# A change to a kernel

A Trainium2 kernel in Tile for eight cores. Each change is traced through the code before it is run; then its result is given, and at the end why.

## The inputs

From the reference program:

~~~python
D_MODEL = 1024
BATCH = 1
SEQ = 256
DEPTH = 2
HEAD_DIM = 64
HEADS_PER_GROUP = 4
ATTN_GROUPS = ((128, 1), (512, 4), (2048, 16))
N_GROUPS = len(ATTN_GROUPS)
ATTN_HEADS = HEADS_PER_GROUP * N_GROUPS
QKV_W = ATTN_HEADS * HEAD_DIM
ATTN_OUT_W = HEADS_PER_GROUP * HEAD_DIM
CONV_W = D_MODEL
CONV_K = 31
D_FF = 2816
ROPE_THETA = 10000.0
EPS = 1e-6
N_BRANCH = 2
N_IN = 3 * QKV_W + 2 * CONV_W + N_BRANCH * D_MODEL
SPLITS = (QKV_W, 2 * QKV_W, 3 * QKV_W, 3 * QKV_W + 2 * CONV_W)
N_MOD = 9
NEG_INF = -1e30
kernel_name = "hybrid_dilated_attn_conformer_conv_macaron"
_drawn_inputs = setup_float32
def setup_float32(seed: int = 0) -> dict:
    key = jax.random.key(0)
    ks = jax.random.split(key, 20)
    f32 = jnp.float32
    nrm = lambda k, shape, scale: (jax.random.normal(k, shape, f32) * scale)
    return {
        "x": nrm(ks[0], (BATCH, SEQ, D_MODEL), 1.0),
        "c": nrm(ks[1], (BATCH, D_MODEL), 1.0),
        "ada_w": nrm(ks[2], (DEPTH, D_MODEL, N_MOD * D_MODEL), 0.5 * D_MODEL ** -0.5),
        "ada_b": nrm(ks[3], (DEPTH, N_MOD * D_MODEL), 0.02),
        "norm_g": 1.0 + nrm(ks[4], (DEPTH, 3, D_MODEL), 0.02),
        "ffn_wg": nrm(ks[5], (DEPTH, 2, D_MODEL, D_FF), D_MODEL ** -0.5),
        "ffn_wu": nrm(ks[6], (DEPTH, 2, D_MODEL, D_FF), D_MODEL ** -0.5),
        "ffn_wd": nrm(ks[7], (DEPTH, 2, D_FF, D_MODEL), D_FF ** -0.5),
        "w_in": nrm(ks[8], (DEPTH, D_MODEL, N_IN), D_MODEL ** -0.5),
        "attn_wo": nrm(ks[9], (DEPTH, ATTN_OUT_W, D_MODEL), ATTN_OUT_W ** -0.5),
        "conv_w": nrm(ks[10], (DEPTH, CONV_K, CONV_W), CONV_K ** -0.5),
        "conv_b": nrm(ks[11], (DEPTH, CONV_W), 0.02),
        "conv_ln_g": 1.0 + nrm(ks[12], (DEPTH, CONV_W), 0.02),
        "conv_ln_b": nrm(ks[13], (DEPTH, CONV_W), 0.02),
        "conv_wo": nrm(ks[14], (DEPTH, CONV_W, D_MODEL), CONV_W ** -0.5),
        "w_out": nrm(ks[15], (DEPTH, D_MODEL, D_MODEL), D_MODEL ** -0.5),
        "final_g": 1.0 + nrm(ks[16], (D_MODEL,), 0.02),
    }
def setup_float32(seed=0):
    import zlib
    import numpy as np
    out = dict(_drawn_inputs(seed))
    spreads = {}
    factors = {'ada_b': 2.75,
     'norm_g': 7.876,
     'conv_b': 29.986,
     'conv_ln_g': 57.306,
     'conv_ln_b': 51.159,
     'final_g': 8.21}
    for name, (base, spread) in spreads.items():
        noise = np.random.default_rng([zlib.crc32(name.encode()), seed]).standard_normal(out[name].shape)
        drawn = base * np.exp(spread * noise) if base else spread * noise
        out[name] = __import__('jax').numpy.asarray(drawn.astype(out[name].dtype))
    for name, factor in factors.items():
        out[name] = (out[name] * factor).astype(out[name].dtype)
    return out
def setup_inputs():
    return {k: jnp.asarray(v).astype(jnp.bfloat16) for k, v in setup_float32(0).items()}
~~~

## The kernel

This version passes the check below. Parts that the changes do not touch are left out, as marked.

~~~python
from contextlib import ExitStack
import heapq
import numpy as np
import ml_dtypes
import concourse.bass as bass
from concourse import mybir
BF = mybir.dt.bfloat16
F32 = mybir.dt.float32
HF = mybir.dt.float16
I32 = mybir.dt.int32
ALU = mybir.AluOpType
ACTF = mybir.ActivationFunctionType
AX = mybir.AxisListType
RG = [list(range(8))]
DEPTH = 2
D = 1024
EPS = 1e-6
NCH = 2
PART_OF_GATE = (1, 2, 2)
FILL = 0.9
TC = 128
TL = 16
KT = 8
FW = [128, 128, 96]
MAGIC = 1595932672.0
RS0, RS1, RS2 = 3.1702726378772197, -2.6554011322111015, 0.663144764791419
SPLIT = {(l, i) for l in range(2) for i in range(3)} - {(0, 0)}
class Order:
    def __init__(self, slots, idle):
        self.heap, self.n, self.now = [], 0, 0.0
        self.free, self.at, self.parked = {}, {}, {}
        self.slots, self.taken, self.done, self.queue = slots, {}, {}, {}
        self.idle = idle
    def push(self, t, gen, value=None):
        self.n += 1
        heapq.heappush(self.heap, (t, self.n, gen, value))
    def spawn(self, gen, wait=0.0):
        self.push(self.now + wait, gen)
    def set(self, event):
        self.at[event] = self.now
        for gen in self.parked.pop(event, ()):
            self.push(self.now, gen)
    def hold(self, eng, time):
        self.free[eng] = max(self.now, self.free.get(eng, 0.0)) + time
    def slot_free(self, tag):
        k = self.taken.get(tag, 0) - self.slots[tag]
        return k < 0 or k in self.done.setdefault(tag, set())
    def take(self, tag):
        k = self.taken.get(tag, 0)
        self.taken[tag] = k + 1
        return k
    def give(self, tag, k):
        self.done.setdefault(tag, set()).add(k)
        while self.queue.get(tag) and self.slot_free(tag):
            self.push(self.now, self.queue[tag].pop(0), self.take(tag))
# ... lines 56 to 84 left out
def input_shard_spec():
    A = ("core_a", "core_b", "hbm")
# ... lines 87 to 100 left out
def _consts():
    ident = np.eye(128, dtype=np.float32)
# ... lines 103 to 108 left out
    hi = np.float32(ml_dtypes.bfloat16(D * EPS))
# ... lines 110 to 114 left out
    cos = np.tile(np.cos(ang), (4, 1))
    sin = np.tile(np.sin(ang), (4, 1))
# ... lines 117 to 126 left out
def kernel(tc, ins, outs):
# ... lines 128 to 135 left out
    with ExitStack() as ctx, tc.sbuf_pool(name="wts", bufs=1) as wp, tc.sbuf_pool(name="work", bufs=2) as sp, \
# ... lines 137 to 140 left out
        def W(tag, shape, dt=BF, bufs=1):
            return wp.tile(shape, dt, name=nm(tag), tag=tag, bufs=bufs)
        def S(tag, shape, dt=HF, bufs=1):
            return sp.tile(shape, dt, name=nm(tag), tag=tag, bufs=bufs)
        PB = {"A": 4, "D": 2, "M": 2}
        def P(tag, shape, dt=F32):
            return ps.tile(shape, dt, name=nm("ps" + tag), tag="ps" + tag, bufs=PB[tag])
        hist = []
        nout = [3]
        def small(o, i):
            nc.scalar.dma_start(out=o, in_=i)
        def load(o, i, paced=True):
            b = nc.sync.dma_start(out=o, in_=i)
            if paced:
                if len(hist) >= nout[0]:
                    tc.add_manual_dep(
# ... lines 157 to 161 left out
        def free(o, i):
            load(o, i, paced=False)
# ... lines 164 to 167 left out
        ident = cb[:, 0:128]
# ... lines 169 to 171 left out
        PARTS = ((0, 16), (16, 40), (40, 72))
        ada_t = {}
        def load_ada(l, part, n0, n1):
            lo, hi = PARTS[part][0] * 128, PARTS[part][1] * 128
            if (l, part) not in ada_t:
# ... lines 177 to 180 left out
        ffn_t = {}
# ... lines 182 to 210 left out
        mix_t = {}
# ... lines 212 to 256 left out
        NSEM = 2 * len(PARTS) + DEPTH * NCH * 10 + NCH + len(SPLIT) * NCH
# ... lines 258 to 260 left out
        def exchange(key, i, **pat):
            o = outT[key[1]] if key[0] == "f" else recv[key][:]
            sem = cc.sems[used[0]]
            used[0] += 1
            inc = cc.remote_dma_broadcast_einops(o, i, remote_sem=sem, **pat)
            cc.wait_inc(sem, inc, acquire=[o])
            return o
# ... lines 268 to 296 left out
        ET = mybir.EngineType
# ... lines 298 to 302 left out
        sc = W("sc", [128, 1], HF)
        nc.vector.scalar_tensor_tensor(sc[:], ct[:], 1.0, c2[:], ALU.add, ALU.mult)
        V, A_, T = nc.vector, nc.scalar, nc.tensor
        HOP = 0.13
        MM = 0.06
        SEND = 2.1
        TINY = 1.25
        od = Order(PB, None)
        xs, mod, vA, vB, diag, st = {}, {}, {}, {}, {}, {}
        def bc_t(v):
            return v.unsqueeze(2).to_broadcast([128, KT, TL])
        def warm():
            gap = yield ("gap",)
            n = min(int((gap - 0.35) * FILL / 0.24), 12)
            if n > 0 and od.slot_free("A") and not od.queue.get("A"):
                k = od.take("A")
                t = P("A", [128, 512])
                for _ in range(n):
                    T.matmul(t[:], lhsT=ident_h[:], rhs=wrm[:], start=True, stop=True)
                od.give("A", k)
# ... lines 323 to 340 left out
        def ada(l, part, early=None):
            n0, n1 = PARTS[part]
            n = n1 - n0
            k = yield ("slot", "A")
            pt = P("A", [128, n])
            w = ada_t[l, part]
            for t in range(n):
                T.matmul(pt[:, t:t + 1], lhsT=w[:, t * 128:(t + 1) * 128], rhs=sc[:], start=True, stop=True)
            yield ("pe", 0.026 * n, HOP)
            loc = S(f"adl{part}", [128, n], F32)
            V.tensor_copy(loc[:], pt[:])
            od.give("A", k)
            yield ("dve", 0.1, HOP)
            exchange(("ada", part), loc[:], repeat="R p f -> S p R f")
            yield (None, 0.0, TINY)
            yield ("on", ("vA", l))
            red = S(f"adr{part}", [128, n], F32)
            V.tensor_reduce(red[:], recv["ada", part][:].rearrange("p r t -> p t r"), AX.X, ALU.add)
            yield ("dve", 0.3, HOP)
            m = S(f"mod{part}", [128, n], F32, bufs=2)
            V.tensor_tensor(m[:], red[:], vA[l][:, n0:n1], ALU.add)
            yield ("dve", 0.1, HOP)
            for j in range(n0 // 8, n1 // 8):
                src = m[:, j * 8 - n0:j * 8 - n0 + 8]
                i, kind = j // 3, j % 3
                if kind == 0:
                    mod[l, i, "B"] = src
                elif kind == 1:
                    a = S(f"A{i}", [128, KT], F32, bufs=2)
                    V.scalar_tensor_tensor(a[:], src, 1.0, vA[l][:, 72 + i * 8:80 + i * 8], ALU.add, ALU.mult)
                    mod[l, i, "A"] = a[:]
                else:
                    a = S(f"G{i}", [128, KT], F32, bufs=2)
                    V.tensor_scalar(a[:], src, 0.5 if i == 1 else 8.0, None, ALU.mult)
                    mod[l, i, "G"] = a[:]
            yield ("dve", 0.08 * (n // 8), HOP)
            od.set(("mod", l, part))
        def vecs(l):
            k = yield ("slot", "M")
            pa = P("M", [128, 96], BF)
            T.transpose(pa[:], vec_t[l][0][:], ident[0:96, 0:96])
            yield ("pe", 0.1, HOP)
            a = W("vA", [128, 96], F32, bufs=2)
            V.tensor_copy(a[:, 0:72], pa[:, 0:72])
            V.tensor_scalar(a[:, 72:96], pa[:, 72:96], 32.0 * RS2, None, ALU.mult)
            vA[l] = a
            od.give("M", k)
            od.set(("vA", l))
            yield ("dve", 0.2, 0.0)
        def vecs2(l):
            k = yield ("slot", "M")
            pb = P("M", [128, 41], BF)
            T.transpose(pb[:], vec_t[l][1][:], ident[0:41, 0:41])
            yield ("pe", 0.1, HOP)
            hb = W("vH", [128, 41], F32, bufs=2)
            V.tensor_scalar(hb[:], pb[:], 0.5, None, ALU.mult)
            od.give("M", k)
            vB[l] = hb
            diag[l] = W("diag", [128, 31, 128], bufs=2)
            yield ("dve", 0.1, HOP)
            for j in range(31):
                V.tensor_scalar(diag[l][:, j, :], ident, vB[l][:, j:j + 1], None, ALU.mult)
                yield ("dve", 0.09, 0.12)
            od.set(("diag", l))
        def msq(c):
            sq = S(f"sq{c}", [128, KT, TL], BF)
            A_.activation(sq[:], xs[c][:], ACTF.Square)
            yield ("act", 0.2, HOP)
            k = yield ("slot", "M")
            ms = P("M", [128, TL])
            T.matmul(ms[:], lhsT=epsr, rhs=ones_bf[0:2, 0:TL], start=True, stop=False)
            for j in range(KT):
                T.matmul(ms[:], lhsT=ones_bf[:], rhs=sq[:, j, :], start=False, stop=j == KT - 1)
            yield ("pe", 0.2, HOP)
            return ms, k
        def keep(c, s):
            q = S(f"qi{c}", [128, TL], F32)
            V.reciprocal(q[:], s)
            st["s", c], st["q", c] = s, q[:]
        def norm(l, i, c):
# ... lines 421 to 430 left out
            h = S(f"hl{c}", [128, KT, TL])
            V.tensor_tensor(h[:], h1[:], bc_t(mod[l, i, "B"]), ALU.add)
            yield ("dve", 0.2, HOP)
            exchange(("h", c), h[:], repeat="R p k t -> S p R k t")
            keep(c, r)
            od.spawn(prep(l, i, c))
            yield (None, 0.0, SEND)
        def after_norm(l, i):
            return (l, i + 1) if i < 2 else (l + 1, 0)
        def prep(l, i, c):
            n = after_norm(l, i)
            if n not in SPLIT:
                return
            yield ("on", ("mod",) + n)
            yield ("on", ("mod", l, PART_OF_GATE[i]))
            As = S(f"As{c}", [128, KT, TL], F32)
            V.tensor_tensor(As[:], bc_t(mod[n + ("A",)]), st["s", c].unsqueeze(1).to_broadcast([128, KT, TL]), ALU.mult)
            yield ("dve", 0.2, HOP)
            GAs = S(f"GAs{c}", [128, KT, TL], F32)
            V.tensor_tensor(GAs[:], As[:], bc_t(mod[l, i, "G"]), ALU.mult)
            yield ("dve", 0.2, HOP)
            xAs = S(f"xAs{c}", [128, KT, TL], F32)
            V.tensor_tensor(xAs[:], As[:], xs[c][:], ALU.mult)
            yield ("dve", 0.2, HOP)
            st["GAs", c], st["xAs", c] = GAs, xAs
            od.set(("prep", l, i, c))
        def rescale(l, i, c):
            ms, k = yield from msq(c)
            v, s, q = ms[:], st["s", c], st["q", c]
            y0 = S(f"ry{c}", [128, TL], I32)
            V.tensor_scalar(y0[:], v.bitcast(I32), -0.5, MAGIC, ALU.mult, ALU.add)
            y = y0[:].bitcast(F32)
            yield ("dve", 0.08, HOP)
            t = S(f"rt_{c}", [128, TL], F32)
            V.tensor_tensor(t[:], y, v, ALU.mult)
            od.give("M", k)
            yq = S(f"ryq{c}", [128, TL], F32)
            V.tensor_tensor(yq[:], y, q, ALU.mult)
            yield ("dve", 0.1, HOP)
            a = S(f"ra{c}", [128, TL], F32)
            V.tensor_tensor(a[:], t[:], y, ALU.mult)
            ts = S(f"rs{c}", [128, TL], F32)
            V.scalar_tensor_tensor(ts[:], t[:], RS2 * RS2, s, ALU.mult, ALU.mult)
            yield ("dve", 0.1, HOP)
            b = S(f"rb{c}", [128, TL], F32)
            V.scalar_tensor_tensor(b[:], a[:], RS1, a[:], ALU.add, ALU.mult)
            yield ("dve", 0.08, HOP)
            pk = S(f"pk{c}", [128, 24], F32)
            V.scalar_tensor_tensor(pk[:, 0:16], b[:], RS0, yq[:], ALU.add, ALU.mult)
            V.scalar_tensor_tensor(pk[:, 16:24].bitcast(HF), b[:], RS0, ts[:], ALU.add, ALU.mult)
            yield ("dve", 0.12, HOP)
            exchange(("n", c), pk[:], repeat="R p f -> S p R f")
            z = S(f"rz{c}", [128, TL], F32, bufs=2)
            V.scalar_tensor_tensor(z[:], b[:], RS0, y, ALU.add, ALU.mult)
            keep(c, z[:])
            yield (None, 0.0, TINY)
            od.set(("rho", l, i, c))
            yield ("dve", 0.2, 0.0)
            yield from prep(l, i, c)
        def rho(c, n):
            return recv["n", c][:, :, 0:TL].unsqueeze(1).to_broadcast([128, n, 8, TL])
        def irho(c):
            return recv["n", c][0:1, :, 16:24].bitcast(HF)
        def tok(x):
            return x.rearrange("p n (r t) -> p n r t", t=TL)
        row = {}
        def rows(l, i, ws):
            yield ("on", ("mod", l, i))
            n = ws[0][:].shape[2]
            b = S("rowB", [128, KT], bufs=2)
            V.tensor_copy(b[:], mod[l, i, "B"])
            rw = S(f"row{n}", [1, len(ws), n])
            row[l, i] = rw
            yield ("dve", 0.06, HOP)
            g = 512 // n
            for j0 in range(0, len(ws), g):
                part = ws[j0:j0 + g]
                k = yield ("slot", "M")
                t = P("M", [128, 512])
                for j, w in enumerate(part):
                    for kk in range(KT):
                        T.matmul(t[0:1, j * n:(j + 1) * n], lhsT=b[:, kk:kk + 1], rhs=w[:, kk, :],
                                 start=j == 0 and kk == 0, stop=j == len(part) - 1 and kk == KT - 1)
                    yield ("pe", KT * MM * n / 128, 0.0)
                yield (None, 0.0, HOP)
                A_.copy(rw[0:1, j0:j0 + len(part), :], t[0:1, 0:len(part) * n].rearrange("p (j n) -> p j n", n=n))
                od.give("M", k)
                yield ("act", 0.2 + len(part) * n / 960, HOP)
            od.set(("row", l, i))
        def final(c):
            yield ("on", ("diag", DEPTH - 1))
            fg = S(f"fg{c}", [128, KT], F32)
            V.tensor_scalar(fg[:], vB[DEPTH - 1][:, 33:41], 64.0 * RS2, None, ALU.mult)
            xa = S(f"xa{c}", [128, KT, TL], F32)
            V.tensor_tensor(xa[:], xs[c][:], bc_t(fg[:]), ALU.mult)
            od.hold("dve", 0.3)
            ms, k = yield from msq(c)
            r = yield from rsqrt(ms[:], TL, f"n{c}")
            od.give("M", k)
            h = S(f"hf{c}", [128, KT, TL])
            V.tensor_tensor(h[:], xa[:], r.unsqueeze(1).to_broadcast([128, KT, TL]), ALU.mult)
            yield ("dve", 0.2, HOP)
            k = yield ("slot", "M")
            fp = P("M", [128, 128], HF)
            T.transpose(fp[:], h[:].rearrange("p k t -> p (k t)"), ident_h[:])
            yield ("pe", 0.1, HOP)
            fl = S(f"fl{c}", [128, 128], BF)
            A_.copy(fl[:], fp[:])
            od.give("M", k)
            yield ("act", 0.16, HOP)
            fo = exchange(("f", c), fl[:], repeat="R (k t) d -> S (R t) k d", sizes=dict(k=KT, t=TL))
            nc.sync.dma_start(out=out[0, c * TC:(c + 1) * TC, :], in_=fo.rearrange("p k d -> p (k d)"))
        def send_partial(Dp, ks, c):
            snd = S(f"snd{c}", [128, 8, KT, TL])
            v = snd[:].rearrange("p s d t -> p d s t")
            for h, eng in enumerate((A_.copy, V.tensor_copy)):
                eng(v[:, 4 * h:4 * h + 4], Dp[h][:].rearrange("p d (s t) -> p d s t", t=TL))
                od.give("D", ks[h])
            od.hold("act", 0.48)
            yield ("dve", 0.6, HOP)
            exchange(("r", c), snd[:], rearrange="R p S k t -> S p R k t")
            yield (None, 0.0, SEND)
        def update(l, i, c):
            rcv = recv["r", c]
            yield ("on", ("mod", l, PART_OF_GATE[i]))
            k = yield ("slot", "M")
            yield from warm()
            sm = P("M", [128, KT, TL])
            for r in range(8):
# ... lines 560 to 575 left out
            xn = S(f"x{c}", [128, KT, TL], F32, bufs=2)
            V.tensor_tensor(xn[:], t[:], xs[c][:], ALU.add)
            xs[c] = xn
            if n in SPLIT:
                exchange(("h", c), h[:], repeat="R p k t -> S p R k t")
                od.hold("dve", 0.2)
                yield (None, 0.0, HOP)
                od.spawn(rescale(*n, c), 0.2)
                yield (None, 0.0, SEND)
            else:
                yield ("dve", 0.2, HOP)
        def swish(l, i, z, k, f, fw, a, c, event):
            n = (l, 2 * i)
            if n in SPLIT:
                yield ("on", ("row",) + n)
                yield ("on", ("rho",) + n + (c,))
                for j in range(2):
                    T.matmul(z[0:fw, j, :], lhsT=row[n][0:1, j, f * 128:f * 128 + fw], rhs=irho(c), start=False, stop=j == 1)
                yield ("pe", 2 * MM, HOP)
                gu = S(f"gu{c}", [128, 2, TC], F32, bufs=2)
                V.tensor_tensor(tok(gu[0:fw]), tok(z[0:fw]), rho(c, 2)[0:fw], ALU.mult)
                od.give("A", k)
                yield ("dve", 0.33, HOP)
                m = S(f"gm{c}", [128, TC], F32, bufs=2)
                V.scalar_tensor_tensor(m[0:fw], gu[0:fw, 0, :], 1.0 / 32, gu[0:fw, 1, :], ALU.mult, ALU.mult)
                od.hold("dve", 0.2)
                th = S(f"th{c}", [128, TC], F32, bufs=2)
                A_.activation(th[0:fw], gu[0:fw, 0, :], ACTF.Tanh, scale=0.5)
                yield ("act", 0.2, HOP)
                V.scalar_tensor_tensor(a[0:fw, f, :], th[0:fw], 1.0, m[0:fw], ALU.add, ALU.mult)
            else:
                th = S(f"th{c}", [128, TC], F32, bufs=2)
                A_.activation(th[0:fw], z[0:fw, 0, :], ACTF.Tanh, scale=0.5)
                yield ("act", 0.2, HOP)
                b = S(f"sg{c}", [128, TC], F32, bufs=2)
                V.scalar_tensor_tensor(b[0:fw], th[0:fw], 1.0, z[0:fw, 0, :], ALU.add, ALU.mult)
                yield ("dve", 0.2, HOP)
                V.scalar_tensor_tensor(a[0:fw, f, :], b[0:fw], 1.0 / 32, z[0:fw, 1, :], ALU.mult, ALU.mult)
                od.give("A", k)
            yield ("dve", 0.2, HOP)
            od.set(event)
        def ffn(l, i, c):
            wg, wu, wd = ffn_t[l, i]
            hT = recv["h", c]
            a = S(f"act{c}", [128, 3, TC])
            split = (l, 2 * i) in SPLIT
            for f, fw in enumerate(FW):
                k = yield ("slot", "A")
                yield from warm()
                z = P("A", [128, 2, TC])
                for j, w in enumerate((wg, wu)):
                    for kk in range(KT):
                        T.matmul(z[0:fw, j, :], lhsT=w[:, kk, f * 128:f * 128 + fw], rhs=hT[:, :, kk, :],
                                 start=j == 0 and kk == 0, stop=j == 1 and kk == KT - 1 and not split)
                yield ("pe", 16 * MM, 0.0)
                od.spawn(swish(l, i, z, k, f, fw, a, c, ("act", l, i, c, f)), 0.0 if split else HOP)
            ks = []
            for _ in range(2):
                ks.append((yield ("slot", "D")))
            Dp = [P("D", [128, 4, TC]) for _ in range(2)]
            for f, fw in enumerate(FW):
                yield ("on", ("act", l, i, c, f))
                for d in range(KT):
                    T.matmul(Dp[d // 4][:, d % 4, :], lhsT=wd[0:fw, f, d * 128:(d + 1) * 128], rhs=a[0:fw, f, :],
                             start=f == 0 and d % 4 == 0, stop=f == 2 and d % 4 == 3)
                yield ("pe", 8 * MM, 0.0)
            yield (None, 0.0, HOP)
            yield from send_partial(Dp, ks, c)
        MIXED = ("q", "k", "g", "a", "v", "ga", "gc")
        def proj(z, ws, l, hT):
            for j, n in enumerate(ws):
                for k in range(KT):
                    T.matmul(z[:, j, :], lhsT=mix_t[l][n][:, k, :], rhs=hT[:, :, k, :], start=j == 0 and k == 0,
                             stop=(l, 1) not in SPLIT and j == len(ws) - 1 and k == KT - 1)
        def shift(z, ws, l, c):
            if (l, 1) in SPLIT:
                yield ("on", ("row", l, 1))
                yield ("on", ("rho", l, 1, c))
                for j, n in enumerate(ws):
                    T.matmul(z[:, j, :], lhsT=row[l, 1][0:1, MIXED.index(n), :], rhs=irho(c),
                             start=False, stop=j == len(ws) - 1)
                yield ("pe", len(ws) * MM, HOP)
            else:
                yield (None, 0.0, HOP)
        def conv(l, c):
            w, cbuf, hT = mix_t[l], st[l]["cbuf"], recv["h", c]
            k = yield ("slot", "A")
            zc = P("A", [128, 2, TC])
            proj(zc, ("a", "g"), l, hT)
            yield ("pe", 16 * MM, 0.0)
            yield from shift(zc, ("a", "g"), l, c)
            if (l, 1) in SPLIT:
                ag = S(f"gu{c}", [128, 2, TC], F32, bufs=2)
                V.tensor_tensor(tok(ag[:]), tok(zc[:]), rho(c, 2), ALU.mult)
                od.give("A", k)
                yield ("dve", 0.33, HOP)
            else:
                ag = zc
            th = S(f"cth{c}", [128, TC], F32)
            A_.activation(th[:], ag[:, 1, :], ACTF.Tanh, scale=0.5)
            yield ("act", 0.16, HOP)
            V.scalar_tensor_tensor(cbuf[:, 30 + c * TC:30 + (c + 1) * TC], th[:], 1.0, ag[:, 0, :], ALU.add, ALU.mult)
            if (l, 1) not in SPLIT:
                od.give("A", k)
            yield ("dve", 0.2, HOP)
            od.set(("cbuf", l, c))
            yield ("on", ("cbuf", l, 0))
            yield ("on", ("diag", l))
            k = yield ("slot", "A")
            cp = P("A", [128, TC])
# ... lines 686 to 692 left out
            yb = S(f"yb{c}", [128, TC])
            A_.activation(yb[:], cp[:], ACTF.Identity, accum_out=sl[:, 0:1])
            yq = S(f"yq{c}", [128, TC], F32)
            A_.activation(yq[:], cp[:], ACTF.Square, accum_out=sl[:, 1:2])
            od.give("A", k)
            yield ("act", 0.5, HOP)
            exchange(("st", c), sl[:], repeat="R p f -> S p R f")
            yield (None, 0.0, TINY)
            sm = S(f"lns{c}", [128, 2], F32)
            V.tensor_reduce(sm[:], recv["st", c][:].rearrange("p r t -> p t r"), AX.X, ALU.add)
            yield ("dve", 0.09, HOP)
            nq = S(f"lnq{c}", [128, 1], F32)
# ... lines 705 to 731 left out
            th = S(f"lnt{c}", [128, TC], F32)
            A_.activation(th[:], zh[:], ACTF.Tanh)
            yield ("act", 0.2, HOP)
            s = S(f"lno{c}", [128, TC])
            V.scalar_tensor_tensor(s[:], th[:], 1.0, zh[:], ALU.add, ALU.mult)
            yield ("dve", 0.2, HOP)
            exchange(("s", c), s[:], repeat="R p f -> S p R f")
            yield (None, 0.0, SEND)
            od.set(("s", l, c))
        def gates(l, c):
            w, hT = mix_t[l], recv["h", c]
            k = yield ("slot", "A")
            z = P("A", [128, 2, TC])
            proj(z, ("ga", "gc"), l, hT)
            yield ("pe", 16 * MM, 0.0)
            yield from shift(z, ("ga", "gc"), l, c)
            tg = S(f"tg{c}", [128, 2, TC], F32)
            if (l, 1) in SPLIT:
                V.tensor_tensor(tok(tg[:]), tok(z[:]), rho(c, 2), ALU.mult)
                od.give("A", k)
                yield ("dve", 0.33, HOP)
                A_.activation(tg[:], tg[:], ACTF.Tanh, scale=0.5)
            else:
                A_.activation(tg[:], z[:], ACTF.Tanh, scale=0.5)
                od.give("A", k)
            yield ("act", 0.26, HOP)
            st["tg", c] = tg
            od.set(("tg", l, c))
        def coef(l, c, ml):
            sel = recv["ml", c][:, 0:6, :].rearrange("p (g e) v -> p g e v", e=2)[:, :, bass.ds(par, 1), :].rearrange(
                "p g e v -> p g (e v)")
            M = S(f"aM{c}", [128, 2], F32)
            V.tensor_reduce(M[:], sel[:, :, 0:2].rearrange("p g v -> p v g"), AX.X, ALU.max)
            yield ("dve", 0.08, HOP)
            dm = S(f"adm{c}", [128, 4, 2], F32)
            V.tensor_tensor(dm[:, 0:3, :], sel[:, :, 0:2], M[:].unsqueeze(1).to_broadcast([128, 3, 2]), ALU.subtract)
            V.tensor_tensor(dm[:, 3, :], ml[:, 0:2], M[:], ALU.subtract)
            yield ("dve", 0.15, HOP)
            ew = S(f"aew{c}", [128, 4, 2], F32)
            A_.activation(ew[:], dm[:], ACTF.Exp, scale=0.125)
            yield ("act", 0.1, HOP)
            lw = S(f"alw{c}", [128, 3, 2], F32)
            V.tensor_tensor(lw[:], ew[:, 0:3, :], sel[:, :, 2:4], ALU.mult)
            yield ("dve", 0.08, HOP)
            Z = S(f"aZ{c}", [128, 2], F32)
            V.tensor_reduce(Z[:], lw[:].rearrange("p g v -> p v g"), AX.X, ALU.add)
            yield ("dve", 0.08, HOP)
            rz = S(f"arz{c}", [128, 2], F32)
            V.reciprocal(rz[:], Z[:])
            yield ("dve", 0.08, HOP)
            cf = S(f"acf{c}", [128, 2], F32)
            V.tensor_tensor(cf[:], rz[:], ew[:, 3, :], ALU.mult)
            yield ("dve", 0.08, HOP)
            st["cf", c] = cf
            od.set(("cf", l, c))
        def mix(l, c):
            w, hT = mix_t[l], recv["h", c]
            if c == 0:
                cbuf = S("cbuf", [128, 30 + 256])
                V.memset(cbuf[:, 0:30], 0.0)
                st[l] = dict(cbuf=cbuf, kT=S("kT", [128, 256]), v=S("v", [128, 2, 128]))
            kT, v, qz, nk = st[l]["kT"], st[l]["v"], qzs[c], c + 1
            k = yield ("slot", "A")
            yield from warm()
            split = (l, 1) in SPLIT
            if split and c == 0:
                od.spawn(rows(l, 1, [w[n] for n in MIXED]))
            z = P("A", [128, 2, TC])
            proj(z, "qk", l, hT)
            yield ("pe", 16 * MM, 0.0)
            od.spawn(conv(l, c))
            yield from shift(z, "qk", l, c)
            qk = S(f"qk{c}", [128, 2, 2, TC])
            tb = rope[:].rearrange("p (s t) -> p s t", s=2)[:, :, c * TC:(c + 1) * TC]
            if split:
                rt = S(f"gu{c}", [128, 2, TC], F32, bufs=2)
                V.tensor_tensor(tok(rt[:]), tok(tb), rho(c, 2), ALU.mult)
                od.hold("dve", 0.33)
                tb = rt[:]
            for s_ in range(2):
                V.tensor_tensor(qk[:, s_], z[:], tb[:, s_].unsqueeze(1).to_broadcast([128, 2, TC]), ALU.mult)
            od.give("A", k)
            yield ("dve", 0.67, 0.0)
            k = yield ("slot", "A")
            zv = P("A", [128, 1, TC])
            proj(zv, "v", l, hT)
            yield ("pe", 8 * MM, 0.0)
            yield from shift(zv, "v", l, c)
            km = yield ("slot", "M")
            rp = P("M", [128, 2, TC])
            T.matmul(rp[:], lhsT=ident, rhs=qk[:, 0], start=True, stop=False)
            T.matmul(rp[:], lhsT=pm, rhs=qk[:, 1], start=False, stop=True)
            yield ("pe", 4 * MM, 0.0)
            vT = S(f"vT{c}", [128, TC])
            if split:
                V.tensor_tensor(tok(vT[:].unsqueeze(1)), tok(zv[:]), rho(c, 1), ALU.mult)
                od.hold("dve", 0.2)
            else:
                A_.copy(vT[:], zv[:, 0, :])
                od.hold("act", 0.16)
            od.give("A", k)
            for h in range(2):
                A_.copy(qz[h * 64:(h + 1) * 64, h, :], rp[h * 64:(h + 1) * 64, 0, :])
            A_.copy(kT[:, c * TC:(c + 1) * TC], rp[:, 1, :])
            od.give("M", km)
            yield ("act", 0.48, HOP)
            od.set(("k", l, c))
            yield ("on", ("k", l, 0))
            ks = yield ("slot", "A")
            sc_ = P("A", [128, 2, nk * TC])
            mk = masks[:, 0:128] if c == 0 else masks[:, 128:384]
            for h in range(2):
                T.matmul(sc_[:, h, :], lhsT=ident, rhs=mk, start=True, stop=False)
                T.matmul(sc_[:, h, :], lhsT=qz[:, h, :], rhs=kT[:, 0:nk * TC], start=False, stop=True)
            yield ("pe", 4 * nk * MM, HOP)
# ... lines 847 to 854 left out
            for h in range(2):
                A_.activation(pr[:, h, :], sc_[:, h, :], ACTF.Exp, scale=0.125, bias=nb[:, h:h + 1],
                              accum_out=ml[:, 2 + h:3 + h])
            od.give("A", ks)
            yield ("act", 0.5 + 0.2 * nk, HOP)
            exchange(("ml", c), ml[:], repeat="R p f -> S p R f")
            od.spawn(coef(l, c, ml), TINY)
            k = yield ("slot", "M")
            vp = P("M", [128, TC], HF)
            T.transpose(vp[:], vT[:], ident_h[:])
            yield ("pe", MM, 0.0)
            pT = S(f"pT{c}", [128, 2, nk, TC])
            ka = []
# ... lines 868 to 897 left out
            T.transpose(op[:], o[:].rearrange("p h e -> p (h e)"), ident_h[:])
            yield ("pe", 0.1, HOP)
            oo = S(f"aoT{c}", [128, TC])
            A_.copy(oo[:], op[:])
            od.give("M", k)
            yield ("act", 0.16, HOP)
            exchange(("o", c), oo[:], repeat="R p f -> S p R f")
            yield (None, 0.0, SEND)
            yield ("on", ("s", l, c))
            yield ("on", ("tg", l, c))
            k = yield ("slot", "A")
            yield from warm()
            yp = P("A", [128, 2, TC])
            oT, sT, tg = recv["o", c], recv["s", c], st["tg", c]
            for r in range(6):
                T.matmul(yp[:, 0, :], lhsT=w["awo"][:, r % 2, :], rhs=oT[:, r, :], start=r == 0, stop=r == 5)
            for r in range(8):
                T.matmul(yp[:, 1, :], lhsT=w["cwo"][:, r, :], rhs=sT[:, r, :], start=r == 0, stop=r == 7)
            yield ("pe", 14 * MM, HOP)
            y2 = S(f"gu{c}", [128, 2, TC], F32, bufs=2)
            for j in range(2):
                V.scalar_tensor_tensor(y2[:, j, :], tg[:, j, :], 1.0, yp[:, j, :], ALU.add, ALU.mult)
            od.give("A", k)
            yield ("dve", 0.4, HOP)
            y = S(f"y{c}", [128, TC])
            V.tensor_tensor(y[:], y2[:, 0, :], y2[:, 1, :], ALU.add)
            yield ("dve", 0.2, HOP)
            ks = []
# ... lines 926 to 947 left out
        def begin():
# ... lines 949 to 960 left out
            for c in range(NCH):
                od.spawn(chunk(c), 6.0 * c)
        def after(event, gen, wait=0.0):
            yield ("on", event)
            yield (None, 0.0, wait)
            yield from gen
        od.spawn(begin())
        od.spawn(after(("act", 0, 0, 0, 2), ada(0, 1)))
        od.spawn(after(("ffn", 0, 0, 0), vecs2(0), 0.8))
        od.spawn(after(("cbuf", 0, 1), ada(0, 2)))
        for l, i, e in ((0, 2, ("mixed", 0, 0)), (1, 0, ("ffn", 0, 2, 0)), (1, 2, ("mixed", 1, 0))):
            if (l, i) in SPLIT:
                od.spawn(after(e, rows(l, i, ffn_t[l, i // 2][0:2])))
        for l in range(1, DEPTH):
            od.spawn(after(("mixed", l - 1, 0), vecs(l), 0.3))
            od.spawn(after(("mixed", l - 1, 0), vecs2(l), 0.6))
            od.spawn(after(("mixed", l - 1, 1), ada(l, 0)))
            od.spawn(after(("ffn", l - 1, 2, 0), ada(l, 1)))
            od.spawn(after(("ffn", l - 1, 2, 1), ada(l, 2)))
        od.run()
~~~

## The check

Each version is built for the chip and then run in the instruction-level simulator with its race detector on. The run must end, and the outputs must be finite and agree with the reference within bounds. A version can fail by a data race, a semaphore race, a deadlock, NaN or inf, wrong values, a read of memory that it has not written, or a refusal by the build. The simulator fills memory that was never written with NaN and refuses most reads of bytes that still belong to an earlier tile. Tile gives a tile its slot at its first write; tiles of one tag take their slots in the order in which the code first writes them, while other ready work may be reordered; a deadlock over slots is found when the kernel is built. The race detector takes semaphore waits and drains, with what follows from them, as order. Queue order serves between TensorE's matmuls and transposes, except in the row-tile case below; on another engine it does not order a compute instruction's write after an earlier compute instruction's read, whatever the distance. It also counts as data races, when nothing orders them, two engines on one PSUM bank and 32-partition quadrant, reads included; two matmuls from different row tiles of one tiling mode into one bank and quadrant; and two Pool instructions in which different Q7 cores both read or both write the same 16 partitions, the cores being counted from each operand's start partition. A wait on an engine's compute instruction covers its earlier compute instructions. Most reads of SBUF or PSUM bytes last written under another tensor's name are refused, padding included.

## Change 1, to the kernel above

~~~diff
--- before.py
+++ after.py
@@ -305,8 +305,9 @@
         V, A_, T = nc.vector, nc.scalar, nc.tensor
         HOP = 0.13
         MM = 0.06
-        SEND = 2.1
-        TINY = 1.25
+        GEN = 0.73
+        SEND = 1.2
+        TINY = 0.6
         od = Order(PB, None)
         xs, mod, vA, vB, diag, st = {}, {}, {}, {}, {}, {}
         def bc_t(v):
@@ -352,7 +353,7 @@
             od.give("A", k)
             yield ("dve", 0.1, HOP)
             exchange(("ada", part), loc[:], repeat="R p f -> S p R f")
-            yield (None, 0.0, TINY)
+            yield ("pool", GEN, TINY)
             yield ("on", ("vA", l))
             red = S(f"adr{part}", [128, n], F32)
             V.tensor_reduce(red[:], recv["ada", part][:].rearrange("p r t -> p t r"), AX.X, ALU.add)
@@ -399,8 +400,8 @@
             diag[l] = W("diag", [128, 31, 128], bufs=2)
             yield ("dve", 0.1, HOP)
             for j in range(31):
-                V.tensor_scalar(diag[l][:, j, :], ident, vB[l][:, j:j + 1], None, ALU.mult)
-                yield ("dve", 0.09, 0.12)
+                A_.activation(diag[l][:, j, :], ident, ACTF.Copy, scale=vB[l][:, j:j + 1])
+                yield ("act", 0.2, 0.1)
             od.set(("diag", l))
         def msq(c):
             sq = S(f"sq{c}", [128, KT, TL], BF)
@@ -434,7 +435,7 @@
             exchange(("h", c), h[:], repeat="R p k t -> S p R k t")
             keep(c, r)
             od.spawn(prep(l, i, c))
-            yield (None, 0.0, SEND)
+            yield ("pool", GEN, SEND)
         def after_norm(l, i):
             return (l, i + 1) if i < 2 else (l + 1, 0)
         def prep(l, i, c):
@@ -483,7 +484,7 @@
             z = S(f"rz{c}", [128, TL], F32, bufs=2)
             V.scalar_tensor_tensor(z[:], b[:], RS0, y, ALU.add, ALU.mult)
             keep(c, z[:])
-            yield (None, 0.0, TINY)
+            yield ("pool", GEN, TINY)
             od.set(("rho", l, i, c))
             yield ("dve", 0.2, 0.0)
             yield from prep(l, i, c)
@@ -493,30 +494,62 @@
             return recv["n", c][0:1, :, 16:24].bitcast(HF)
         def tok(x):
             return x.rearrange("p n (r t) -> p n r t", t=TL)
-        row = {}
+        row, col = {}, {}
+        def shift_of(l, i):
+            b = S("rowB", [128, KT], bufs=2)
+            V.tensor_copy(b[:], mod[l, i, "B"])
+            od.hold("dve", 0.06)
+            return b
         def rows(l, i, ws):
             yield ("on", ("mod", l, i))
-            n = ws[0][:].shape[2]
-            b = S("rowB", [128, KT], bufs=2)
-            V.tensor_copy(b[:], mod[l, i, "B"])
-            rw = S(f"row{n}", [1, len(ws), n])
+            b = shift_of(l, i)
+            rw = S("rowqk", [1, len(ws), 128])
             row[l, i] = rw
-            yield ("dve", 0.06, HOP)
-            g = 512 // n
-            for j0 in range(0, len(ws), g):
-                part = ws[j0:j0 + g]
-                k = yield ("slot", "M")
-                t = P("M", [128, 512])
-                for j, w in enumerate(part):
-                    for kk in range(KT):
-                        T.matmul(t[0:1, j * n:(j + 1) * n], lhsT=b[:, kk:kk + 1], rhs=w[:, kk, :],
-                                 start=j == 0 and kk == 0, stop=j == len(part) - 1 and kk == KT - 1)
-                    yield ("pe", KT * MM * n / 128, 0.0)
-                yield (None, 0.0, HOP)
-                A_.copy(rw[0:1, j0:j0 + len(part), :], t[0:1, 0:len(part) * n].rearrange("p (j n) -> p j n", n=n))
-                od.give("M", k)
-                yield ("act", 0.2 + len(part) * n / 960, HOP)
+            yield (None, 0.0, 0.06 + HOP)
+            k = yield ("slot", "M")
+            t = P("M", [128, 512])
+            for j, w in enumerate(ws):
+                for kk in range(KT):
+                    T.matmul(t[0:1, j * 128:(j + 1) * 128], lhsT=b[:, kk:kk + 1], rhs=w[:, kk, :],
+                             start=j == 0 and kk == 0, stop=j == len(ws) - 1 and kk == KT - 1)
+                yield ("pe", KT * MM, 0.0)
+            yield (None, 0.0, HOP)
+            A_.copy(rw[:], t[0:1, 0:len(ws) * 128].rearrange("p (j n) -> p j n", n=128))
+            od.give("M", k)
+            yield ("act", 0.2 + len(ws) * 0.13, HOP)
             od.set(("row", l, i))
+        def cols(l, i, ws):
+            yield ("on", ("mod", l, i))
+            b = shift_of(l, i)
+            yield (None, 0.0, 0.06 + HOP)
+            k = yield ("slot", "M")
+            t = P("M", [128, len(ws)])
+            for j, (w, fw) in enumerate(ws):
+                for kk in range(KT):
+                    T.matmul(t[0:fw, j:j + 1], lhsT=w(kk), rhs=b[:, kk:kk + 1], start=kk == 0, stop=kk == KT - 1)
+                yield ("pe", KT * 0.026, 0.0)
+            yield (None, 0.0, HOP)
+            n = len(ws)
+            full = [j for j in range(n) if ws[j][1] == 128]
+            bc = S(f"bc{n}", [128, 3, n], F32, bufs=2)
+            for v, f in enumerate((1.0, 0.5, 1.0 / 32)):
+                for lo, hi, p in ((0, len(full), 128), (len(full), n, ws[-1][1])):
+                    if hi > lo:
+                        V.tensor_scalar(bc[0:p, v, lo:hi], t[0:p, lo:hi], f, None, ALU.mult)
+            od.give("M", k)
+            yield ("dve", 0.3, HOP)
+            col[l, i] = bc
+            od.set(("col", l, i))
+        def ffn_cols(l, i):
+            wg, wu, _ = ffn_t[l, i]
+            return [((lambda kk, w=w, f=f, fw=fw: w[:, kk, f * 128:f * 128 + fw]), fw)
+                    for f, fw in enumerate(FW) for w in (wg, wu)]
+        def shifts(l, i):
+            if i == 1:
+                yield from rows(l, 1, [mix_t[l][n] for n in "qk"])
+                yield from cols(l, 1, [((lambda kk, n=n: mix_t[l][n][:, kk, :]), 128) for n in MIXED])
+            else:
+                yield from cols(l, i, ffn_cols(l, i // 2))
         def final(c):
             yield ("on", ("diag", DEPTH - 1))
             fg = S(f"fg{c}", [128, KT], F32)
@@ -549,7 +582,7 @@
             od.hold("act", 0.48)
             yield ("dve", 0.6, HOP)
             exchange(("r", c), snd[:], rearrange="R p S k t -> S p R k t")
-            yield (None, 0.0, SEND)
+            yield ("pool", GEN, SEND)
         def update(l, i, c):
             rcv = recv["r", c]
             yield ("on", ("mod", l, PART_OF_GATE[i]))
@@ -579,29 +612,32 @@
             if n in SPLIT:
                 exchange(("h", c), h[:], repeat="R p k t -> S p R k t")
                 od.hold("dve", 0.2)
+                od.spawn(rescale(*n, c), 0.2 + HOP)
+                if c == 0:
+                    od.spawn(shifts(*n))
                 yield (None, 0.0, HOP)
-                od.spawn(rescale(*n, c), 0.2)
-                yield (None, 0.0, SEND)
+                yield ("pool", GEN, SEND)
             else:
                 yield ("dve", 0.2, HOP)
         def swish(l, i, z, k, f, fw, a, c, event):
             n = (l, 2 * i)
             if n in SPLIT:
-                yield ("on", ("row",) + n)
                 yield ("on", ("rho",) + n + (c,))
-                for j in range(2):
-                    T.matmul(z[0:fw, j, :], lhsT=row[n][0:1, j, f * 128:f * 128 + fw], rhs=irho(c), start=False, stop=j == 1)
-                yield ("pe", 2 * MM, HOP)
                 gu = S(f"gu{c}", [128, 2, TC], F32, bufs=2)
                 V.tensor_tensor(tok(gu[0:fw]), tok(z[0:fw]), rho(c, 2)[0:fw], ALU.mult)
                 od.give("A", k)
                 yield ("dve", 0.33, HOP)
-                m = S(f"gm{c}", [128, TC], F32, bufs=2)
-                V.scalar_tensor_tensor(m[0:fw], gu[0:fw, 0, :], 1.0 / 32, gu[0:fw, 1, :], ALU.mult, ALU.mult)
-                od.hold("dve", 0.2)
+                yield ("on", ("col",) + n)
+                bc = col[n]
+                gp = S(f"gp{c}", [128, TC], F32)
+                A_.activation(gp[0:fw], gu[0:fw, 0, :], ACTF.Identity, scale=1.0 / 32, bias=bc[0:fw, 2, 2 * f:2 * f + 1])
                 th = S(f"th{c}", [128, TC], F32, bufs=2)
-                A_.activation(th[0:fw], gu[0:fw, 0, :], ACTF.Tanh, scale=0.5)
-                yield ("act", 0.2, HOP)
+                A_.activation(th[0:fw], gu[0:fw, 0, :], ACTF.Tanh, scale=0.5, bias=bc[0:fw, 1, 2 * f:2 * f + 1])
+                od.hold("act", 0.4)
+                yield (None, 0.0, 0.2 + HOP)
+                m = S(f"gm{c}", [128, TC], F32)
+                V.scalar_tensor_tensor(m[0:fw], gu[0:fw, 1, :], bc[0:fw, 0, 2 * f + 1:2 * f + 2], gp[0:fw], ALU.add, ALU.mult)
+                yield ("dve", 0.2, HOP)
                 V.scalar_tensor_tensor(a[0:fw, f, :], th[0:fw], 1.0, m[0:fw], ALU.add, ALU.mult)
             else:
                 th = S(f"th{c}", [128, TC], F32, bufs=2)
@@ -618,7 +654,6 @@
             wg, wu, wd = ffn_t[l, i]
             hT = recv["h", c]
             a = S(f"act{c}", [128, 3, TC])
-            split = (l, 2 * i) in SPLIT
             for f, fw in enumerate(FW):
                 k = yield ("slot", "A")
                 yield from warm()
@@ -626,9 +661,9 @@
                 for j, w in enumerate((wg, wu)):
                     for kk in range(KT):
                         T.matmul(z[0:fw, j, :], lhsT=w[:, kk, f * 128:f * 128 + fw], rhs=hT[:, :, kk, :],
-                                 start=j == 0 and kk == 0, stop=j == 1 and kk == KT - 1 and not split)
+                                 start=j == 0 and kk == 0, stop=j == 1 and kk == KT - 1)
                 yield ("pe", 16 * MM, 0.0)
-                od.spawn(swish(l, i, z, k, f, fw, a, c, ("act", l, i, c, f)), 0.0 if split else HOP)
+                od.spawn(swish(l, i, z, k, f, fw, a, c, ("act", l, i, c, f)), HOP)
             ks = []
             for _ in range(2):
                 ks.append((yield ("slot", "D")))
@@ -641,40 +676,41 @@
                 yield ("pe", 8 * MM, 0.0)
             yield (None, 0.0, HOP)
             yield from send_partial(Dp, ks, c)
-        MIXED = ("q", "k", "g", "a", "v", "ga", "gc")
-        def proj(z, ws, l, hT):
+        MIXED = ("v", "g", "a", "ga", "gc")
+        def proj(z, ws, l, hT, shifted=True):
             for j, n in enumerate(ws):
                 for k in range(KT):
                     T.matmul(z[:, j, :], lhsT=mix_t[l][n][:, k, :], rhs=hT[:, :, k, :], start=j == 0 and k == 0,
-                             stop=(l, 1) not in SPLIT and j == len(ws) - 1 and k == KT - 1)
-        def shift(z, ws, l, c):
-            if (l, 1) in SPLIT:
-                yield ("on", ("row", l, 1))
-                yield ("on", ("rho", l, 1, c))
-                for j, n in enumerate(ws):
-                    T.matmul(z[:, j, :], lhsT=row[l, 1][0:1, MIXED.index(n), :], rhs=irho(c),
-                             start=False, stop=j == len(ws) - 1)
-                yield ("pe", len(ws) * MM, HOP)
-            else:
-                yield (None, 0.0, HOP)
+                             stop=shifted and j == len(ws) - 1 and k == KT - 1)
+        def col1(l, n, v=0):
+            j = MIXED.index(n)
+            return col[l, 1][:, v, j:j + 1]
         def conv(l, c):
             w, cbuf, hT = mix_t[l], st[l]["cbuf"], recv["h", c]
             k = yield ("slot", "A")
             zc = P("A", [128, 2, TC])
-            proj(zc, ("a", "g"), l, hT)
-            yield ("pe", 16 * MM, 0.0)
-            yield from shift(zc, ("a", "g"), l, c)
+            proj(zc, "ag", l, hT)
+            yield ("pe", 16 * MM, HOP)
+            th = S(f"cth{c}", [128, TC], F32)
             if (l, 1) in SPLIT:
+                yield ("on", ("rho", l, 1, c))
                 ag = S(f"gu{c}", [128, 2, TC], F32, bufs=2)
                 V.tensor_tensor(tok(ag[:]), tok(zc[:]), rho(c, 2), ALU.mult)
                 od.give("A", k)
                 yield ("dve", 0.33, HOP)
+                yield ("on", ("col", l, 1))
+                ap = S(f"gp{c}", [128, TC], F32)
+                A_.activation(th[:], ag[:, 1, :], ACTF.Tanh, scale=0.5, bias=col1(l, "g", 1))
+                od.hold("act", 0.2)
+                V.tensor_scalar(ap[:], ag[:, 0, :], col1(l, "a"), None, ALU.add)
+                od.hold("dve", 0.2)
+                yield (None, 0.0, 0.2 + HOP)
+                a = ap[:]
             else:
-                ag = zc
-            th = S(f"cth{c}", [128, TC], F32)
-            A_.activation(th[:], ag[:, 1, :], ACTF.Tanh, scale=0.5)
-            yield ("act", 0.16, HOP)
-            V.scalar_tensor_tensor(cbuf[:, 30 + c * TC:30 + (c + 1) * TC], th[:], 1.0, ag[:, 0, :], ALU.add, ALU.mult)
+                A_.activation(th[:], zc[:, 1, :], ACTF.Tanh, scale=0.5)
+                yield ("act", 0.16, HOP)
+                a = zc[:, 0, :]
+            V.scalar_tensor_tensor(cbuf[:, 30 + c * TC:30 + (c + 1) * TC], th[:], 1.0, a, ALU.add, ALU.mult)
             if (l, 1) not in SPLIT:
                 od.give("A", k)
             yield ("dve", 0.2, HOP)
@@ -697,7 +733,7 @@
             od.give("A", k)
             yield ("act", 0.5, HOP)
             exchange(("st", c), sl[:], repeat="R p f -> S p R f")
-            yield (None, 0.0, TINY)
+            yield ("pool", GEN, TINY)
             sm = S(f"lns{c}", [128, 2], F32)
             V.tensor_reduce(sm[:], recv["st", c][:].rearrange("p r t -> p t r"), AX.X, ALU.add)
             yield ("dve", 0.09, HOP)
@@ -736,21 +772,21 @@
             V.scalar_tensor_tensor(s[:], th[:], 1.0, zh[:], ALU.add, ALU.mult)
             yield ("dve", 0.2, HOP)
             exchange(("s", c), s[:], repeat="R p f -> S p R f")
-            yield (None, 0.0, SEND)
+            yield ("pool", GEN, SEND)
             od.set(("s", l, c))
         def gates(l, c):
             w, hT = mix_t[l], recv["h", c]
             k = yield ("slot", "A")
             z = P("A", [128, 2, TC])
             proj(z, ("ga", "gc"), l, hT)
-            yield ("pe", 16 * MM, 0.0)
-            yield from shift(z, ("ga", "gc"), l, c)
+            yield ("pe", 16 * MM, HOP)
             tg = S(f"tg{c}", [128, 2, TC], F32)
             if (l, 1) in SPLIT:
                 V.tensor_tensor(tok(tg[:]), tok(z[:]), rho(c, 2), ALU.mult)
                 od.give("A", k)
                 yield ("dve", 0.33, HOP)
-                A_.activation(tg[:], tg[:], ACTF.Tanh, scale=0.5)
+                for j, n in enumerate(("ga", "gc")):
+                    A_.activation(tg[:, j, :], tg[:, j, :], ACTF.Tanh, scale=0.5, bias=col1(l, n, 1))
             else:
                 A_.activation(tg[:], z[:], ACTF.Tanh, scale=0.5)
                 od.give("A", k)
@@ -794,13 +830,18 @@
             k = yield ("slot", "A")
             yield from warm()
             split = (l, 1) in SPLIT
-            if split and c == 0:
-                od.spawn(rows(l, 1, [w[n] for n in MIXED]))
             z = P("A", [128, 2, TC])
-            proj(z, "qk", l, hT)
+            proj(z, "qk", l, hT, not split)
             yield ("pe", 16 * MM, 0.0)
             od.spawn(conv(l, c))
-            yield from shift(z, "qk", l, c)
+            if split:
+                yield ("on", ("row", l, 1))
+                yield ("on", ("rho", l, 1, c))
+                for j in range(2):
+                    T.matmul(z[:, j, :], lhsT=row[l, 1][0:1, j, :], rhs=irho(c), start=False, stop=j == 1)
+                yield ("pe", 2 * MM, HOP)
+            else:
+                yield (None, 0.0, HOP)
             qk = S(f"qk{c}", [128, 2, 2, TC])
             tb = rope[:].rearrange("p (s t) -> p s t", s=2)[:, :, c * TC:(c + 1) * TC]
             if split:
@@ -816,7 +857,6 @@
             zv = P("A", [128, 1, TC])
             proj(zv, "v", l, hT)
             yield ("pe", 8 * MM, 0.0)
-            yield from shift(zv, "v", l, c)
             km = yield ("slot", "M")
             rp = P("M", [128, 2, TC])
             T.matmul(rp[:], lhsT=ident, rhs=qk[:, 0], start=True, stop=False)
@@ -824,7 +864,8 @@
             yield ("pe", 4 * MM, 0.0)
             vT = S(f"vT{c}", [128, TC])
             if split:
-                V.tensor_tensor(tok(vT[:].unsqueeze(1)), tok(zv[:]), rho(c, 1), ALU.mult)
+                vr = S(f"vr{c}", [128, 1, TC], F32)
+                V.tensor_tensor(tok(vr[:]), tok(zv[:]), rho(c, 1), ALU.mult)
                 od.hold("dve", 0.2)
             else:
                 A_.copy(vT[:], zv[:, 0, :])
@@ -835,6 +876,10 @@
             A_.copy(kT[:, c * TC:(c + 1) * TC], rp[:, 1, :])
             od.give("M", km)
             yield ("act", 0.48, HOP)
+            if split:
+                yield ("on", ("col", l, 1))
+                A_.activation(vT[:], vr[:, 0, :], ACTF.Identity, bias=col1(l, "v"))
+                od.hold("act", 0.2)
             od.set(("k", l, c))
             yield ("on", ("k", l, 0))
             ks = yield ("slot", "A")
@@ -858,7 +903,8 @@
             od.give("A", ks)
             yield ("act", 0.5 + 0.2 * nk, HOP)
             exchange(("ml", c), ml[:], repeat="R p f -> S p R f")
-            od.spawn(coef(l, c, ml), TINY)
+            od.hold("pool", GEN)
+            od.spawn(coef(l, c, ml), GEN + TINY)
             k = yield ("slot", "M")
             vp = P("M", [128, TC], HF)
             T.transpose(vp[:], vT[:], ident_h[:])
@@ -902,7 +948,7 @@
             od.give("M", k)
             yield ("act", 0.16, HOP)
             exchange(("o", c), oo[:], repeat="R p f -> S p R f")
-            yield (None, 0.0, SEND)
+            yield ("pool", GEN, SEND)
             yield ("on", ("s", l, c))
             yield ("on", ("tg", l, c))
             k = yield ("slot", "A")
@@ -968,9 +1014,6 @@
         od.spawn(after(("act", 0, 0, 0, 2), ada(0, 1)))
         od.spawn(after(("ffn", 0, 0, 0), vecs2(0), 0.8))
         od.spawn(after(("cbuf", 0, 1), ada(0, 2)))
-        for l, i, e in ((0, 2, ("mixed", 0, 0)), (1, 0, ("ffn", 0, 2, 0)), (1, 2, ("mixed", 1, 0))):
-            if (l, i) in SPLIT:
-                od.spawn(after(e, rows(l, i, ffn_t[l, i // 2][0:2])))
         for l in range(1, DEPTH):
             od.spawn(after(("mixed", l - 1, 0), vecs(l), 0.3))
             od.spawn(after(("mixed", l - 1, 0), vecs2(l), 0.6))
~~~

### Trace

1. Hunks in order:
   - New constant `GEN` and new values of `SEND`, `TINY`; the exchange yields become `("pool", GEN, ...)`. Emission timing only.
   - `diag` built by ScalarE: `A_.activation(diag[l][:, j, :], ident, ACTF.Copy, scale=...)`.
   - `rows` reduced to q and k (tag `rowqk`, one M bank). New `shift_of` (tag `rowB`), `cols` (one M bank, tags `bc6`/`bc5`, [128,3,n]), `ffn_cols`, `shifts`.
   - `update` spawns `rescale` earlier and `shifts(*n)` for c == 0; the spawn loop at the end goes.
   - `swish`: no row matmuls; adds `gp{c}`; `gm{c}` gets one buffer.
   - `ffn`: `stop` at the last matmul. `proj` gains `shifted`; `shift` is deleted.
   - `conv`, `gates`, `mix` take the shift as a per-partition bias; new tag `vr{c}`.

2. Algebra: does dropping the `irho` matmuls keep the value? Formerly (z + row·irho)·rho. `rho` is z'/s with z' = poly·y, and `irho` is poly·t·RS2²·s with t = y·v, so the product is z'²·v·RS2². With z' ≈ 1/(RS2·√v) that is 1. The bias is therefore plain `mod[l, i, "B"]` times W, which is what `cols` computes. In `swish`: `th` = tanh(0.5·gu0 + 0.5·Bg), from v = 1. `gp` = gu0/32 + Bg/32, from v = 2. `m` = (gu1 + Bu)·gp, from v = 0; then (th + 1)·m. This matches the former formula.

3. Indices. `ffn_cols` runs f outer, (wg, wu) inner: widths 128,128,128,128,96,96, so gate is column 2f and up 2f+1, as `bc[0:fw, 2, 2 * f:2 * f + 1]` and `bc[0:fw, 0, 2 * f + 1:2 * f + 2]` read. Lambda defaults bind w, f, fw per item. For the mixer, `MIXED.index(n)` in `col1` uses the list that built `cols`. In `proj(zc, "ag", ...)` the characters give a in half 0 and g in half 1, as before.

4. Unwritten bytes in `cols`? For n = 6, `full` = [0,1,2,3]; loops read t[0:128, 0:4] and t[0:96, 4:6]. PSUM rows 96..127 of columns 4 and 5 are unwritten and unread. `bc` rows 96..127 there are also unwritten; f = 2 reads only 0:96. For n = 5 the second range is 5:5 and is skipped.

5. Accumulation in `cols`. Each column j has `start=kk == 0`, eight matmuls, then the next column. The next start clears bits over the bank, not data, by the Trainium skill's PSUM page; column j-1 has finished all eight by then. Columns of other owners lie in other banks. In `rows`, start occurs once; column block j = 1 finds clear bits, overwrites at kk = 0, then adds. Both hold.

6. q/k group: `proj(z, "qk", l, hT, not split)` leaves stop False, then j = 0 and j = 1 add with stop at j = 1. The waits on `("row", l, 1)` and `("rho", l, 1, c)` stand inline. `row[l, 1][0:1, j, :]` order is q, k, from `for n in "qk"`.

7. Removed waits. `shift` carried row and rho waits for conv, gates, v and qk. conv waits rho before `tok(zc[:])` and col before `col1`. In `mix`, v follows the inline rho wait, and `vT` waits col. `gates` now has neither wait: it reads `rho(c, 2)` and `col[l, 1]` directly. Could it be emitted early? Its spawn is in a left-out line. In the left-out parts of `mix` after `od.set(("k", l, c))`, or of `conv` after cbuf, both events have passed. Printed lines do not show an early spawn, so no failure follows here; this is an open risk.

8. Who writes `mod` before `shift_of`? `yield ("on", ("mod", l, i))`: part 1 holds j = 2..4 (G0, B1, A1), part 2 holds B2, part 0 holds B0. All cover the B read. `ffn_t` entries existed at set-up, since the removed loop indexed them there. `mix_t[l]` is filled in left-out lines.

9. Slots in emission: do four A holders starve the shift? `rows`, `cols` and `rescale` take M only, and `rows` and `cols` await no event while holding it. `ada` needs A, but `prep` waits `("mod",) + n` before h goes out, ahead of any z of that sublayer. The M holder `rows` gives before `cols` takes. No ring.

10. Tile slots with one `gp{c}` and one `gm{c}`. Suppose col comes late: gu0, gu1, gu2 are emitted, then gp0, th0, gp1, th1, gp2, th2, then m0, a0, m1, and so on. gu2 (two buffers) waits for m0; gp1 waits for m0; th2 waits for a0; m1 waits for a0. m0 needs gu0, gp0 and `bc`, none of them behind gu2. z2's bank is held by gu2, yet `cols` uses M. Ready work may pass the blocked writes, so the chain unwinds: m0, a0, gp1, gu2. In the mixer, gu takes ag, then rt: two buffers; y2 comes after all their readers are emitted. `bc6` has three users on two buffers; its third write awaits swish readers of (0,2), which depend on nothing in (1,2).

11. Operand legality. ScalarE takes scale or bias as [128,1] pointers, fp32 here, by the skill's ScalarE page. `ident` and `diag` are SBUF. `V.tensor_scalar(ap[:], ..., col1(l, "a"), None, ALU.add)` has an fp32 pointer. The stt producing `m` has two SBUF inputs starting at partition 0. `cols` reads one PSUM tensor per DVE instruction. Matmul with `rhs=b[:, kk:kk + 1]`, one column, has the shape that `ada` uses, and fp16 against the weights occurs in `proj`.

12. Cross-core reuse of `recv["n", c]`: each remaining read (gu, ag, rt, vr, tg, irho) feeds the partial sums sent in `("r", c)`, which every core needs before its next `n`. No new reader stands outside that chain. The exchange count is unchanged, so `NSEM` still fits.

13. Space: gp adds 1 KiB over both chunks, vr 1 KiB, bc little; gm loses 1 KiB and the rows shrink from about 3.2 KB to 512 B. The sum falls.

14. Scheduler: `hold` takes any engine name; how `run` treats "pool" is left out, but `free.get(eng, 0.0)` needs no entry.

15. Weighing: no fault is certain. The riskiest new access is the read of `rho` and `col1` in `gates`, closed only if its spawn follows the col wait in `mix` or `conv`. The riskiest shown one is `bc`, closed by `yield ("on", ("col",) + n)`. The forecast is that the version passes.

Verdict before the run: it passes the check (chance of passing: 82 in 100).

### Result

The version deadlocked.

~~~text
concourse.bass_interp.DeadlockException: Deadlock detected!
Tile gm0_375_1722 (needed by I-1723, InstTensorScalarPtr from kernel.py::639) is waiting for a slot of tag 'gm0' of pool 'work' (bufs=1); all of that tag's slots are held by gm0_366_1697.
Tile gp0_378_1730 (needed by I-1731, InstActivation from kernel.py::633) is waiting for a slot of tag 'gp0' of pool 'work' (bufs=1); all of that tag's slots are held by gp0_372_1707.
If the tiles on a line above must be live at the same time, raise bufs= for their tag or give some of them another tag.
Core 0, ins I-1724, InstTensorScalarPtr from kernel.py::641 deadlocked waiting for instruction I-1723, InstTensorScalarPtr from kernel.py::639 to start in instruction I-1724
Core 0, ins I-1726, InstTensorTensor from kernel.py::454 deadlocked waiting for instruction I-1724, InstTensorScalarPtr from kernel.py::641 to start in instruction I-1726
Core 0, ins I-1728, InstTensorScalarPtr from kernel.py::462 deadlocked waiting for instruction I-1726, InstTensorTensor from kernel.py::454 to start in instruction I-1728
Core 0, ins I-1733, InstActivation from kernel.py::635 deadlocked waiting for instruction I-1731, InstActivation from kernel.py::633 to start in instruction I-1733
Core 0, ins I-1734, InstTensorScalarPtr from kernel.py::641 deadlocked waiting for instruction I-1723, InstTensorScalarPtr from kernel.py::639 to complete in instruction I-1734
Core 0, ins I-1734, InstTensorScalarPtr from kernel.py::641 deadlocked waiting for instruction I-1728, InstTensorScalarPtr from kernel.py::462 to start in instruction I-1734
Core 0, ins I-1735, InstActivation from kernel.py::403 deadlocked waiting for instruction I-1733, InstActivation from kernel.py::635 to start in instruction I-1735
Core 0, ins I-1737, InstTensorScalarPtr from kernel.py::639 deadlocked waiting for instruction I-1731, InstActivation from kernel.py::633 to complete in instruction I-1737
[cut]
~~~

## Trying a fix

The message's line 639 writes `m` and 641 writes `a`. `gm0_375_1722` needs the one slot that `gm0_366_1697` holds until its reader I-1724 has run; I-1724 stands behind I-1723 on VectorE and cannot start. gp0_378_1730 waits likewise for gp0_372_1707, whose reader is I-1723. The rest is cut. The change gave `gm{c}` one buffer and put `yield ("dve", 0.2, HOP)` between `m` and `a`, while `m` is reached by a plain wait of `0.2 + HOP`. VectorE's backlog likely delayed `a` past the next chunk's `m`. A repair must let two products live. Writing the product over `gp`, with two buffers of that tag, does so in the bytes of the former pair. The tag's other place, in `conv`, needs the same count.

~~~diff
--- before.py
+++ after.py
@@ -630,5 +630,5 @@
                 yield ("on", ("col",) + n)
                 bc = col[n]
-                gp = S(f"gp{c}", [128, TC], F32)
+                gp = S(f"gp{c}", [128, TC], F32, bufs=2)
                 A_.activation(gp[0:fw], gu[0:fw, 0, :], ACTF.Identity, scale=1.0 / 32, bias=bc[0:fw, 2, 2 * f:2 * f + 1])
                 th = S(f"th{c}", [128, TC], F32, bufs=2)
@@ -636,8 +636,7 @@
                 od.hold("act", 0.4)
                 yield (None, 0.0, 0.2 + HOP)
-                m = S(f"gm{c}", [128, TC], F32)
-                V.scalar_tensor_tensor(m[0:fw], gu[0:fw, 1, :], bc[0:fw, 0, 2 * f + 1:2 * f + 2], gp[0:fw], ALU.add, ALU.mult)
+                V.scalar_tensor_tensor(gp[0:fw], gu[0:fw, 1, :], bc[0:fw, 0, 2 * f + 1:2 * f + 2], gp[0:fw], ALU.add, ALU.mult)
                 yield ("dve", 0.2, HOP)
-                V.scalar_tensor_tensor(a[0:fw, f, :], th[0:fw], 1.0, m[0:fw], ALU.add, ALU.mult)
+                V.scalar_tensor_tensor(a[0:fw, f, :], th[0:fw], 1.0, gp[0:fw], ALU.add, ALU.mult)
             else:
                 th = S(f"th{c}", [128, TC], F32, bufs=2)
@@ -700,5 +699,5 @@
                 yield ("dve", 0.33, HOP)
                 yield ("on", ("col", l, 1))
-                ap = S(f"gp{c}", [128, TC], F32)
+                ap = S(f"gp{c}", [128, TC], F32, bufs=2)
                 A_.activation(th[:], ag[:, 1, :], ACTF.Tanh, scale=0.5, bias=col1(l, "g", 1))
                 od.hold("act", 0.2)
~~~

The product no longer takes a slot, so I-1723's successor in the patched build can run before the older `a`. The third `gp` waits for the first `a`, exactly as the third `th` does, and the message places that `a` earlier. Space stays equal: two 512-byte tiles per chunk. The in-place operands match element for element. The remaining risk is that `gu`, `th` and `gp`, with two buffers each, meet a tighter emission order later, or that the unseen `gates` spawn is early. Chance of passing: 77 in 100.

The patched version passed the check.

The run confirms that the patch cures the fault for the check; the patched version was not run on a chip. It keeps the change and gives up only the separate tile for `m`: the third `gp` now waits for the first `a`. "the next chunk's `m`" is wrong: `gm0` belongs to chunk 0, so it is the next f's. "A repair must let two products live" is too strict: emitting `a` right after `m`, with no `yield` between them, would also put the reader ahead of the next write. The message names no reader of either held tile, so that I-1724 and I-1723 are those readers is inferred from the code, and the backlog rests on the left-out `run`. `gu{c}`, with two buffers, remains a place to mend.

## Why change 1 failed

The rule is read off the message: an instruction that waited for a slot kept the listed later ones of its engine from starting. Where an engine keeps its instructions in the order written, as the message shows for VectorE here, a slot's last reader must therefore not stand behind the write that wants the slot, on one engine. Before the change `gm{c}` had two buffers, and only one yield, on ScalarE's time, lay between the emission of `m` and that of `a`.

On a chip. The build stops while the instructions are being ordered, so no program exists and nothing reaches a chip.

The trace in hindsight. Step 10 had the fault in hand: "m1 waits for a0". Just before, it had listed "m0, a0, m1" as the emission order, which no line guarantees, and it closed with "Ready work may pass the blocked writes, so the chain unwinds". That took reordering for granted between two instructions on one engine. The printed code has a `yield` between the write of `m` and its reader, three generators per chunk (`FW` has three entries), and the diff line that lowers `gm` from `bufs=2` to one. Those show that `m1` can be emitted before `a0`.

The same step let gu2 wait for m0 when gu2 comes first on VectorE; under the message's rule that order would block too. No run showed it: the printed message names no `gu0`, and the patched version passed with two `gu` buffers. Step 15 then ranked the read in `gates` as riskiest and left the buffer counts out; the patched version passed with that read unchanged.

To carry over. Where a change lowers `bufs=` of a tag written by several interleaved generators, or moves its writes or last readers, count the tiles that can be written before the first one's last reader is emitted. If that reader sits on the same engine behind the write that wants the slot, or waits for something that does, one slot too few can deadlock the build.
